# A change to a kernel

A Trainium2 kernel in Tile. Each change is traced through the code before it is run; then its result is given, and at the end why.

## The inputs

From the reference program:

~~~python
D_MODEL = 1024
BATCH = 1
SEQ = 512
DEPTH = 2
N_A_LAYERS = (DEPTH + 1) // 2
N_B_LAYERS = DEPTH - N_A_LAYERS
GDN_HEADS = 8
GDN_HEAD_DIM = 128
GDN_WIDTH = GDN_HEADS * GDN_HEAD_DIM
GDN_CONV = 4
GDN_CHUNK = 64
NSA_HEADS = 16
NSA_GROUPS = 4
NSA_HPG = NSA_HEADS // NSA_GROUPS
NSA_HEAD_DIM = 64
NSA_WIDTH = NSA_HEADS * NSA_HEAD_DIM
CMP_BLOCK = 32
CMP_STRIDE = 16
CMP_HIDDEN = 2 * NSA_HEAD_DIM
SEL_BLOCK = 64
TOP_N = 16
WINDOW = 512
Q_BLOCK = 128
N_BRANCHES = 3
N_KV_PARTS = 2 * N_BRANCHES
REL_BUCKETS = 32
REL_MAX_DIST = 128
MOE_GROUPS = 4
MOE_EXPERTS_PER_GROUP = 4
MOE_EXPERTS = MOE_GROUPS * MOE_EXPERTS_PER_GROUP
MOE_TOP_K = 2
MOE_HIDDEN = 256
DEEPNORM_ALPHA = (2 * DEPTH) ** 0.25
DEEPNORM_BETA = (8 * DEPTH) ** -0.25
LN_EPS = 1e-5
NORM_EPS = 1e-6
NEG_INF = -1e30
kernel_name = 'hybrid_gdn_nsa_hmoe_deepnorm'
~~~

The reference program's inputs, by name, type and shape:

~~~text
x: float32 [1, 512, 1024]
gdn_w_in: float32 [1, 1024, 4112]
gdn_conv_w: float32 [1, 4, 3072]
gdn_a_log: float32 [1, 8]
gdn_dt_bias: float32 [1, 8]
gdn_norm_w: float32 [1, 128]
gdn_w_o: float32 [1, 1024, 1024]
nsa_w_kv: float32 [1024, 1536]
cmp_k_pos: float32 [32, 64]
cmp_k_w1: float32 [2048, 128]
cmp_k_w2: float32 [128, 64]
cmp_v_pos: float32 [32, 64]
cmp_v_w1: float32 [2048, 128]
cmp_v_w2: float32 [128, 64]
nsa_w_in: float32 [1, 1024, 1072]
nsa_w_o: float32 [1, 1024, 1024]
rel_bias: float32 [32, 16]
ln_mix_g: float32 [2, 1024]
ln_mix_b: float32 [2, 1024]
ln_ffn_g: float32 [2, 1024]
ln_ffn_b: float32 [2, 1024]
moe_w_grp: float32 [2, 1024, 4]
moe_b_grp: float32 [2, 4]
moe_w_rt: float32 [2, 1024, 16]
moe_b_rt: float32 [2, 16]
moe_w_gate: float32 [2, 16, 1024, 256]
moe_w_up: float32 [2, 16, 1024, 256]
moe_w_down: float32 [2, 16, 256, 1024]
~~~

## The kernel

This version passes the check below. Parts that the changes do not touch are left out, as marked.

~~~python
import math
from contextlib import ExitStack
import numpy as _np
import concourse.bacc as _bacc
import concourse.bass as bass
import concourse.tile as _tile
from concourse import mybir
from concourse.bass_utils import run_bass_kernel_spmd as _run
F32 = mybir.dt.float32
F32R = mybir.dt.float32r
F16 = mybir.dt.float16
I32 = mybir.dt.int32
AF = mybir.ActivationFunctionType
OP = mybir.AluOpType
AX = mybir.AxisListType
PSUM = bass.MemoryType.PSUM
DRAM = bass.MemoryType.DRAM
T, D, P = 512, 1024, 128
NT, KC = T // P, D // P
GH = 8
NH, NG, HD = 16, 4, 64
E, EG, EH = 16, 4, 256
CAP = T
HOT = 128
ALPHA = 4.0 ** 0.25
NEG = -1e30
SK = 640
NRAW, NRAW2 = 3, 7
def _consts():
    c = {}
    i = _np.arange(P)
    c["ident"] = _np.eye(P)
    c["triu"] = i[:, None] <= i[None, :]
    c["ones"] = _np.ones((P, P))
    s, t = i[:, None], i[None, :]
    c["m1"] = (s // 64 == t // 64) & (s % 64 < 32) & (t % 64 >= 32)
    c["m2"] = (s < 64) & (t >= 64)
    c["striu"] = s < t
    c["iota"] = _np.broadcast_to(t, (P, P))
    z = _np.zeros((P, P))
    z[:, :EG] = EG - _np.arange(EG)
    z[:, EG:EG + E] = HOT * _np.arange(E)
    z[:, EG + E:EG + E + NT] = i[:, None] + P * _np.arange(NT)
    z[:, 32] = i >= 31
    c["misc"] = z
    return c
def _onehot():
    d = _np.arange(-512, 512)
    n = _np.maximum(d, 0)
    nf = _np.maximum(n, 1).astype(_np.float32)
    large = 16 + (_np.log(nf / _np.float32(16)) / _np.float32(math.log(8.0)) * _np.float32(16)).astype(_np.int32)
    b = _np.where(n < 16, n, _np.minimum(large, 31))
    oh = _np.zeros((33, 1024), _np.float32)
    oh[_np.where(d < 0, 32, b), _np.arange(1024)] = 1.0
    return _np.ascontiguousarray(_np.concatenate([oh, oh[:, ::-1]], 1))
_OH = _onehot()
_C = _consts()
_CN = list(_C)
_CST = _np.ascontiguousarray(_np.concatenate([_np.asarray(_C[k], _np.float32) for k in _CN], 1))
class K:
    def __init__(self, ctx, tc, A, out, dbg=None):
        self.ctx, self.tc, self.nc, self.A, self.out, self.dbg = ctx, tc, tc.nc, A, out, dbg or {}
        self.n = 0
        self.cp = ctx.enter_context(self.pool("cp"))
        self.dr = ctx.enter_context(tc.tile_pool(name="dr", bufs=1, space=DRAM))
# ... lines 66 to 68 left out
        self.cst = self.cp.tile([P, len(_CN) * P], F32, name="cst")
        nc.sync.dma_start(self.cst, A["cst"])
        self.c = {k: self.cst[:, i * P:(i + 1) * P] for i, k in enumerate(_CN)}
        self.ident = self.c["ident"]
        m = self.c["misc"]
        self.c["rowok"] = m[:, 32:33]
        self.c["rev"], self.c["ebase"], self.c["tval"] = m[:, :EG], m[:, EG:EG + E], m[:, EG + E:EG + E + NT]
        self.mh = self.cp.tile([P, 4], F32, name="mh")
        nc.gpsimd.memset(self.mh, -0.5)
        self.one = self.cp.tile([P, 1], F32, name="one")
        nc.gpsimd.memset(self.one, 1.0)
    def pool(self, name, side="left"):
        return self.tc.tile_pool(name=name, bufs=1, side=side, reuse_waits="tile")
    def psum(self, name):
        return self.tc.tile_pool(name=name, bufs=1, space=PSUM, reuse_waits="tile")
    def t(self, pool, shape, tag, dt=F32, bufs=None):
        self.n += 1
        return pool.tile(list(shape), dt, name=f"{tag}_{self.n}", tag=tag, **({} if bufs is None else {"bufs": bufs}))
    def bank(self, tag="mm", bufs=2, dt=F32):
        return self.t(self.ps, [P, 512], tag, dt, bufs)
    def raw(self, src, shape):
        i = self.nraw
        self.nraw += 1
        if self.ring == 2 or self.ring == 3 and i % (NRAW + NRAW2) >= NRAW:
            w = self.t(self.wp2, [P, 2048], "raw2", bufs=NRAW2)
        else:
            w = self.t(self.wp, [P, 2048], "raw", bufs=NRAW)
        v = w[:, :shape[0] * shape[1]].rearrange("p (a b) -> p a b", b=shape[1])
        if isinstance(src, list):
            n = P // len(src)
            for i, a in enumerate(src):
                self.nc.sync.dma_start(v[i * n:(i + 1) * n], a)
        else:
            self.nc.sync.dma_start(v, src)
        return v
    def split(self, dst, src, hi="act", lo="pool"):
        nc = self.nc
        h, l = dst
        if hi == "act":
            nc.scalar.copy(h, src)
        elif hi == "dve":
            nc.vector.tensor_copy(h, src)
        if lo == "both":
            n = src.shape[1] // 2
            nc.vector.tensor_tensor(l[:, :n], src[:, :n], h[:, :n], op=OP.subtract)
            nc.gpsimd.tensor_tensor(l[:, n:], src[:, n:], h[:, n:], op=OP.subtract)
            return
        e = nc.vector if lo == "dve" else nc.gpsimd
        e.tensor_tensor(l, src, h, op=OP.subtract)
    def spl(self, pool, src, n, bufs, lo="pool"):
        a, b = src.shape[1:]
        h = self.t(pool, [P, n], "wh", F32R, bufs)[:, :a * b].rearrange("p (a b) -> p a b", b=b)
        l = self.t(pool, [P, n], "wl", F32R, bufs)[:, :a * b].rearrange("p (a b) -> p a b", b=b)
        self.split((h, l), src, "act", lo)
        return h, l
    def mm3(self, ps, a, b, start, stop):
        nc = self.nc
        nc.tensor.matmul(ps, a[0], b[0], start=start, stop=False)
        nc.tensor.matmul(ps, a[0], b[1], start=False, stop=False)
        nc.tensor.matmul(ps, a[1], b[0], start=False, stop=stop)
    def dump(self, name, ap):
        if name in self.dbg:
            self.nc.sync.dma_start(self.dbg[name], ap)
    def load_xT(self, pool):
        nc, A = self.nc, self.A
        x = self.chunks(pool)
        xs = []
        for tt in range(NT // 2):
            r = self.t(self.wp, [P, 2048], "raw", bufs=NRAW).rearrange("p (a b) -> p a b", b=D)
            nc.sync.dma_start(r, A["x"][0, tt * 2 * P:(tt + 1) * 2 * P, :].rearrange("(a p) b -> p a b", p=P))
            xs += [r[:, a, :].rearrange("p (a k) -> p k a", k=KC) for a in range(2)]
        for k in range(KC):
            ps = self.bank(("mm", "kq", "sm", "o")[k % 4])
            for tt in range(NT):
                nc.tensor.transpose(ps[:, tt * P:(tt + 1) * P], xs[tt][:, k, :], self.ident)
            self.split((x[0][k], x[1][k]), ps, "act", "dve")
        return x
    def chunks(self, pool):
        return tuple([self.t(pool, [P, T], n, F32R, KC) for _ in range(KC)] for n in ("xh", "xl"))
    def proj(self, ps, w, x, c0, m):
        for k in range(KC):
            a = (w[0][:, k, c0:c0 + m], w[1][:, k, c0:c0 + m])
            self.mm3(ps, a, (x[0][k], x[1][k]), k == 0, k == KC - 1)
    def proj_raw(self, pool, ps, raw, x):
        for i in range(2):
            w = self.spl(pool, raw[:, 4 * i:4 * i + 4, :], 4 * P, 3, "dve")
            for k in range(4):
                a = (w[0][:, k, :], w[1][:, k, :])
                kk = 4 * i + k
                self.mm3(ps, a, (x[0][kk], x[1][kk]), kk == 0, kk == KC - 1)
    def gdn(self, xp):
        nc, A, tc = self.nc, self.A, self.tc
        g_left = ExitStack()
        gp = g_left.enter_context(self.pool("gp"))
        t = lambda shape, tag, dt=F32, bufs=1: self.t(gp, shape, tag, dt, bufs)
        w_in = A["gdn_w_in"][0].rearrange("(p k) c -> p k c", k=KC)
        cw = t([P, 4, 24], "cw")
        cwr = t([96, P], "cwr")
        nc.sync.dma_start(cwr, A["gdn_conv_w"][0].rearrange("j (c p) -> (j c) p", p=P))
        ps = self.bank("sm", 2)
# ... lines 169 to 181 left out
        x = self.load_xT(xp)
        wab = self.spl(gp, self.raw(w_in[:, :, 4 * D:4 * D + 16], (KC, 16)), 4 * P, 3, "dve")
        ps = self.bank()
        self.proj(ps[:16, :], wab, x, 0, 16)
# ... lines 186 to 195 left out
        ps = self.bank("sm", 2)
# ... lines 197 to 204 left out
        col = lambda tag: t([P, NT, GH], tag)
        gc, ngc, gl, beta, hbeta, nbegc, kd0, egl = (col(n) for n in
                                                    ("gc", "ngc", "gl", "beta", "hbeta", "nbegc", "kd0", "egl"))
        f = lambda a: a.rearrange("p a b -> p (a b)")
        nc.vector.tensor_copy(f(gc), psc[:, 0:32])
        nc.vector.tensor_scalar(f(ngc), psc[:, 0:32], -1.0, None, op0=OP.mult)
        nc.vector.tensor_copy(f(gl), psc[:, 32:64])
        nc.vector.tensor_tensor(f(kd0), f(gl), f(gc), op=OP.subtract)
        nc.scalar.activation(f(kd0), f(kd0), AF.Exp)
        nc.scalar.activation(f(egl), f(gl), AF.Exp)
        nc.scalar.activation(f(nbegc), f(gc), AF.Exp)
        nc.scalar.activation(beta, gb[:, :, 8:16], AF.Exp)
# ... lines 217 to 226 left out
        S = {}
        grp = lambda part, g: self.raw(w_in[:, :, part * D + g * 2 * P: part * D + (g + 1) * 2 * P], (KC, 2 * P))
        pend = []
        def step(n=1):
            for _ in range(n):
                pend[:] = [a for a in pend if next(a, True) is None]
        def heads(part, g0, g1, after):
            for g in range(g0, g1):
                wcol = grp(part, g)
                for hh in range(2):
                    h = 2 * g + hh
                    ps = self.bank()
                    self.proj_raw(gp, ps, wcol[:, :, hh * P:(hh + 1) * P], x)
                    a = after(h, ps)
                    next(a)
                    step()
                    pend.append(a)
        def conv(part, h, ps, dst):
            ci = part * GH + h
            y = dst if dst is not None else t([P, T], "y2", bufs=2)
            nc.scalar.mul(y, ps, cw[:, 3, ci:ci + 1])
            for j in (1, 2, 3):
                nc.vector.scalar_tensor_tensor(y[:, j:], ps[:, :T - j], cw[:, 3 - j, ci:ci + 1], y[:, j:],
                                               op0=OP.mult, op1=OP.add)
            th = t([P, T], "th", bufs=1)
            nc.scalar.activation(th, y, AF.Tanh, scale=0.5)
            nc.vector.scalar_tensor_tensor(y, th, 1.0, y, op0=OP.add, op1=OP.mult)
            return y
        def on_k(h, ps):
            S[h, "k"] = conv(1, h, ps, t([P, T], "k", bufs=GH))
            yield
            yield from self.gdn_k(t, S, h, S[h, "k"], beta, nbegc, kd0, ngc, d_gc, d_br)
        def on_q(h, ps):
            q = conv(0, h, ps, t([P, T], "q", bufs=GH))
            yield
            self.gdn_q(t, S, h, q, d_gc)
        def on_v(h, ps):
            y = conv(2, h, ps, None)
            yield
            pv = self.bank("kq", 2)
            for j in range(NT):
                nc.tensor.transpose(pv[:, j * P:(j + 1) * P], y[:, j * P:(j + 1) * P], self.ident)
            S[h, "vb"] = vb = t([P, NT, P], "vb", bufs=GH + 1)
            nc.vector.tensor_tensor(vb, pv.rearrange("p (a b) -> p a b", b=P),
                                    hbeta[:, :, h:h + 1].to_broadcast([P, NT, P]), op=OP.mult)
# ... lines 272 to 288 left out
        def on_z(h, ps):
            o = S[h, "o"]
            tz = t([P, T], "th", bufs=1)
            nc.scalar.activation(tz, ps, AF.Tanh, scale=0.5)
            z = t([P, T], "y2", bufs=2)
            nc.vector.scalar_tensor_tensor(z, tz, 1.0, ps, op0=OP.add, op1=OP.mult)
            nc.vector.scalar_tensor_tensor(o, z, nw, o, op0=OP.mult, op1=OP.mult)
            yield
# ... lines 297 to 342 left out
        at = t([P, NT, P], "at", bufs=GH)
        nc.vector.tensor_tensor(at, v4(pkk), e3, op=OP.mult)
        nc.gpsimd.tensor_tensor(at, at, v4(brb), op=OP.mult)
# ... lines 346 to 371 left out
    def gdn_base(self, t):
        nc = self.nc
        V = nc.gpsimd
        NI = GH * NT
# ... lines 376 to 382 left out
        X = b32(Xf)
# ... lines 384 to 409 left out
        at = S[h, "at"]
# ... lines 411 to 413 left out
        def mm(l, r):
            ps = self.bank("kq", 2)
            for j in range(NT):
                nc.tensor.matmul(ps[:, j * P:(j + 1) * P], l[:, j, :], r[:, j, :], start=True, stop=True)
            return v4(ps)
# ... lines 419 to 425 left out
        nc.vector.tensor_tensor(at, xdt, mm(y2, xdt), op=OP.subtract)
        S[h, "xt"] = at
    def gdn_state(self, t, S, heads, egl):
# ... lines 429 to 431 left out
        for h in heads:
            pk = self.bank("kq", 2)
            for j in range(NT):
                nc.tensor.transpose(pk[:, j * P:(j + 1) * P], S[h, "k"][:, j * P:(j + 1) * P], self.ident)
# ... lines 436 to 439 left out
        for j in range(NT):
            c = slice(j * P, (j + 1) * P)
            for h in heads:
# ... lines 443 to 455 left out
                if j < NT - 1:
                    ps = self.bank("sm", 2)[:, :P]
                    nc.tensor.matmul(ps, S[h, "kd"][:, j, :], vn, start=True, stop=True)
                    s = t([P, P], "st", bufs=2 * len(heads))
                    if j:
                        nc.vector.scalar_tensor_tensor(s, st[h], egl[:, j, h:h + 1], ps, op0=OP.mult, op1=OP.add)
                    else:
                        nc.vector.tensor_copy(s, ps)
                    st[h] = s
        for h in heads:
# ... lines 466 to 479 left out
            nc.vector.tensor_tensor(o, pc, o, op=OP.mult)
    def vec_bcast(self, pool, src, tag):
        v = self.t(pool, [P, D], tag)
        self.nc.sync.dma_start(v, src.to_broadcast([P, D]))
        return v
    def ln_stats(self, pool, y, half):
        if half == 0:
            self.lns = self.t(pool, [P, 2, 6], "ln_s", bufs=4)
        self.nc.vector.bn_stats(self.lns[:, half, :], y[:, half * 512:(half + 1) * 512])
        return self.lns
    def layer_norm(self, pool, y, stt, g, b, mix):
        nc = self.nc
# ... lines 492 to 494 left out
        nc.vector.tensor_scalar(rs, mv[:, 1:2], 1e-5, None, op0=OP.add)
        nc.gpsimd.tensor_tensor(rs, rs, self.mh[:, 0:1], op=OP.pow)
        if mix:
            nc.vector.scalar_tensor_tensor(mv[:, 3:4], mv[:, 0:1], -1.0, rs, op0=OP.mult, op1=OP.mult)
            nc.scalar.activation(y, y, AF.Identity, bias=mv[:, 3:4], scale=rs)
            nc.gpsimd.tensor_tensor(y, y, g, op=OP.mult)
            nc.vector.tensor_tensor(y, y, b, op=OP.add)
        else:
            nc.vector.scalar_tensor_tensor(y, y, mv[:, 0:1], g, op0=OP.subtract, op1=OP.mult)
            nc.vector.scalar_tensor_tensor(y, y, rs, b, op0=OP.mult, op1=OP.add)
    def w_o_ln(self, pool, wview, x, res, y, g, b, after):
        nc = self.nc
        st = [self.t(pool, [P, 2, 6], "ln_s", bufs=4) for _ in range(NT)]
        for nh in range(2):
            c = slice(nh * 512, (nh + 1) * 512)
            w = [self.spl(self.sp, self.raw(wview(kq, c), (4, 512)), 2048, 3, "both") for kq in range(2)]
            ps = [self.bank("mm", 4) for _ in range(NT)]
            rr = [res(tt, c) for tt in range(NT)]
            def mms(tt, kq):
                m = slice(tt * P, (tt + 1) * P)
                for k in range(4):
                    kk = kq * 4 + k
                    self.mm3(ps[tt], (x[0][kk][:, m], x[1][kk][:, m]), (w[kq][0][:, k, :], w[kq][1][:, k, :]),
                             kk == 0, kk == KC - 1)
            if nh == 0:
                for tt in range(NT):
                    mms(tt, 0)
            for tt in range(NT):
                for kq in range(1 - nh, 2):
                    mms(tt, kq)
                if nh and tt:
                    after(tt - 1)
                nc.vector.scalar_tensor_tensor(y[:, tt, c], rr[tt], ALPHA, ps[tt], op0=OP.mult, op1=OP.add)
                nc.vector.bn_stats(st[tt][:, nh, :], y[:, tt, c])
                if nh:
                    self.layer_norm(pool, y[:, tt, :], st[tt], g, b, False)
        after(NT - 1)
    def moe_prep(self, mp, layer):
        nc, A = self.nc, self.A
        R = {"layer": layer}
        R["w"] = self.t(mp, [P, KC, EG + E], "wgr")
        nc.sync.dma_start(R["w"][:, :, :EG], A["moe_w_grp"][layer].rearrange("(p k) c -> p k c", k=KC))
        nc.sync.dma_start(R["w"][:, :, EG:], A["moe_w_rt"][layer].rearrange("(p k) c -> p k c", k=KC))
        R["b"] = self.t(mp, [P, EG + E], "bgr")
        nc.sync.dma_start(R["b"][:, :EG], A["moe_b_grp"][layer:layer + 1].to_broadcast([P, EG]))
        nc.sync.dma_start(R["b"][:, EG:], A["moe_b_rt"][layer:layer + 1].to_broadcast([P, E]))
        R["M"] = self.t(mp, [P, NT, E], "rM", F16)
        R["tv"] = self.t(mp, [P, 2, NT, E], "rtv", F16)
# ... lines 543 to 547 left out
        R["ids"] = self.bank("ids", 1)
        return R
    def route(self, R, tt, h):
        nc = self.nc
# ... lines 552 to 558 left out
        ps = self.bank("tp", 3)
# ... lines 560 to 562 left out
    def choose(self, mp, R):
        nc = self.nc
        V = nc.vector
        t = lambda shape, tag, dt=F32, bufs=1: self.t(mp, shape, tag, dt, bufs)
        L = R["L"]
        B, B2 = [P, NT, EG], [P, NT, EG, EG]
        G = L[:, :, :EG]
# ... lines 570 to 574 left out
        def first(dst):
            V.tensor_reduce(wm, w[:, 1], axis=AX.X, op=OP.max)
            V.tensor_tensor(dst, w[:, 1], bc(wm), op=OP.is_equal)
# ... lines 578 to 609 left out
        ps = self.bank("tp", 3)
# ... lines 611 to 616 left out
        for i in range(2):
            V.tensor_tensor(pa[:, i], a12[:, i], rank, op=OP.mult)
        sb, sp = R["sbase"], R["spos"]
        V.tensor_reduce(sp, pa, axis=AX.X, op=OP.add)
        for tt in range(NT):
            self.slot_ids(mp, R, tt, 0, R["ids"][:, tt * E:(tt + 1) * E])
# ... lines 623 to 625 left out
        def rest():
            V.tensor_reduce(gsum, w[:, 0], axis=AX.X, op=OP.add)
            V.scalar_tensor_tensor(rg, p2e, 1.0, gsum, op0=OP.add, op1=OP.mult)
            gate = R["gate"]
            V.reciprocal(gate[:, 0], rg)
            V.tensor_tensor(gate[:, 1], p2e, gate[:, 0], op=OP.mult)
            V.tensor_reduce(sb, pb, axis=AX.X, op=OP.add)
            V.scalar_tensor_tensor(R["slot"], sp, HOT - 1.0, sb, op0=OP.min, op1=OP.add)
            V.scalar_tensor_tensor(R["ghot"], sp, float(HOT), gate, op0=OP.is_lt, op1=OP.mult)
        R["rest"] = rest
    def slot_ids(self, pool, R, tt, j, ps):
        nc = self.nc
        for i in range(2):
            o = self.t(pool, [P, P], "oh16", F16, 4)
            sp = R["spos"][:, i, tt:tt + 1]
            if j:
                pj = self.t(pool, [P, 1], "opj", bufs=2)
                nc.vector.tensor_scalar(pj, sp, float(-j * HOT), None, op0=OP.add)
                sp = pj
            nc.vector.tensor_scalar(o, self.iota16, sp, None, op0=OP.is_equal)
            nc.tensor.matmul(ps, o, R["tv"][:, i, tt, :], start=i == 0, stop=i == 1)
    def expert_weights(self, layer, e):
        A = self.A
        pick = (lambda w: w[layer, e]) if isinstance(e, int) else (
            lambda w: w[layer, bass.ds(e, 1)].rearrange("o a b -> (o a) b"))
        src = [pick(A["moe_w_" + n]) for n in ("gate", "up", "down")]
        g = self.raw(src[0].rearrange("(p k) c -> p k c", k=KC), (KC, EH))
        u = self.raw(src[1].rearrange("(p k) c -> p k c", k=KC), (KC, EH))
        d = self.raw(src[2].rearrange("(p j) c -> p j c", j=2), (2, D))
        return g, u, d
    def expert_split(self, raws):
        nc = self.nc
        g, u, d = raws
        gu = []
        for i in range(2):
            h = self.t(self.sp, [P, 2048], "wh", F32R, 3).rearrange("p (a b c) -> p a b c", a=4, b=2)
            l = self.t(self.sp, [P, 2048], "wl", F32R, 3).rearrange("p (a b c) -> p a b c", a=4, b=2)
            for b, w in ((0, g), (1, u)):
                self.split((h[:, :, b, :], l[:, :, b, :]), w[:, 4 * i:4 * i + 4, :], "act",
                           "pool" if b and i else "dve")
            gu.append((h.rearrange("p a b c -> p a (b c)"), l.rearrange("p a b c -> p a (b c)")))
        return gu, self.spl(self.sp, d, 2048, 3)
    def expert(self, ep, ws, idx, d_h, dst):
        nc = self.nc
        gu, dn = ws
        t = lambda shape, tag, dt=F32, bufs=2: self.t(ep, shape, tag, dt, bufs)
        hg = t([P, D], "hg")
        nc.gpsimd.indirect_dma_start(out=hg, out_offset=None, in_=d_h,
                                     in_offset=bass.IndirectOffsetOnAxis(ap=idx, axis=0))
        hv = hg.rearrange("p (a k) -> p k a", k=KC)
        gh, gl = t([P, KC, P], "hgh", F32R), t([P, KC, P], "hgl", F32R)
        for i in range(2):
            ps = self.bank("tp", 3)
            for k in range(4):
                nc.tensor.transpose(ps[:, k * P:(k + 1) * P], hv[:, 4 * i + k, :], self.ident)
            v = ps.rearrange("p (a b) -> p a b", b=P)
            nc.scalar.copy(gh[:, 4 * i:4 * i + 4, :], v)
            nc.vector.tensor_tensor(gl[:, 4 * i:4 * i + 4, :], v, gh[:, 4 * i:4 * i + 4, :], op=OP.subtract)
        yield
        ps = self.bank("mm", 4)
        for k in range(KC):
            h, l = gu[k // 4]
            self.mm3(ps, (gh[:, k, :], gl[:, k, :]), (h[:, k % 4, :], l[:, k % 4, :]), k == 0, k == KC - 1)
            if k == 3:
                yield
        th = t([P, EH], "eth")
        nc.scalar.activation(th, ps[:, :EH], AF.Tanh, scale=0.5)
        hd = t([P, EH], "ehd")
        nc.vector.scalar_tensor_tensor(hd, th, 1.0, ps[:, :EH], op0=OP.add, op1=OP.mult)
        nc.vector.tensor_tensor(hd, hd, ps[:, EH:], op=OP.mult)
        yield
        pt = self.bank("tp", 3)
        hdv = hd.rearrange("p (a j) -> p j a", j=2)
        for j in range(2):
            nc.tensor.transpose(pt[:, j * P:(j + 1) * P], hdv[:, j, :], self.ident)
        dh, dl = t([P, 2, P], "ehh", F32R), t([P, 2, P], "ehl", F32R)
        v = pt[:, :2 * P].rearrange("p (a b) -> p a b", b=P)
        nc.scalar.mul(dh, v, 0.5)
        nc.vector.scalar_tensor_tensor(dl, v, 0.5, dh, op0=OP.mult, op1=OP.subtract)
        yield
        ye = t([P, D], "ye")
        for n in range(2):
            c = slice(n * 512, (n + 1) * 512)
            ps = self.bank("mm", 4)
            for j in range(2):
                self.mm3(ps, (dh[:, j, :], dl[:, j, :]), (dn[0][:, j, c], dn[1][:, j, c]), j == 0, j == 1)
            (nc.scalar.copy if n else nc.vector.tensor_copy)(ye[:, c], ps)
        nc.sync.dma_start(dst, ye)
    def gather(self, d_y, slot):
        y = self.t(self.wp2, [P, 2, D], "raw2", bufs=NRAW2)
        for i in (1, 0):
            self.nc.gpsimd.indirect_dma_start(out=y[:, i], out_offset=None, in_=d_y,
                                              in_offset=bass.IndirectOffsetOnAxis(ap=slot[:, i], axis=0))
        return y
    def combine(self, h, y, gate):
        nc = self.nc
        nc.scalar.mul(y[:, 1], y[:, 1], gate[:, 1])
        nc.gpsimd.tensor_tensor(y[:, 1], y[:, 1], h, op=OP.add)
        nc.vector.scalar_tensor_tensor(h, y[:, 0], gate[:, 0], y[:, 1], op0=OP.mult, op1=OP.add)
    def moe(self, mp, R, h, d_h):
        nc, A, tc = self.nc, self.A, self.tc
        layer = R["layer"]
        ids = self.t(mp, [P, E], "ids")
        nc.vector.tensor_reduce(ids, R["ids"][:, :NT * E].rearrange("p (t e) -> p e t", e=E), axis=AX.X, op=OP.add)
# ... lines 730 to 732 left out
        ps = self.bank("tp", 3)
# ... lines 734 to 737 left out
        nc.vector.tensor_copy(cmi, cm)
        R["y"] = d_y = self.t(self.dr, [E * HOT, D], f"d_y{layer}")
        d_yo = self.t(self.dr, [E * (CAP - HOT), D], f"d_yo{layer}")
        d_io = self.t(self.dr, [P, CAP // HOT, E], f"d_io{layer}", I32)
        with self.pool("ep", "right") as ep:
            X = {}
            def go(e):
                if e in X:
                    next(X[e], None)
            def start(e):
                if e < E:
                    ws = self.expert_split(self.expert_weights(layer, e))
                    X[e] = self.expert(ep, ws, idx[:, e:e + 1], d_h, d_y[e * HOT:(e + 1) * HOT, :])
                    next(X[e])
            start(0)
# ... lines 753 to 759 left out
            self.ring = 1
            R["pre"]()
            self.ring = 2
            n = nc.values_load(cmi[0:1, 0:1], min_val=0, max_val=T)
            with tc.If(n > HOT):
                for j in range(1, CAP // HOT):
                    pi = self.bank("tp", 3)
                    for tt in range(NT):
                        self.slot_ids(ep, R, tt, j, pi[:, tt * E:(tt + 1) * E])
                    f = self.t(ep, [P, E], "of", bufs=2)
                    nc.vector.tensor_reduce(f, pi[:, :NT * E].rearrange("p (t e) -> p e t", e=E), axis=AX.X, op=OP.add)
                    io = self.t(ep, [P, E], "oi", I32, 2)
                    nc.vector.tensor_copy(io, f)
                    nc.sync.dma_start(d_io[:, j, :], io)
                with tc.For_i(0, E, 1) as e:
                    ws = self.expert_split(self.expert_weights(layer, e))
                    for j in range(1, CAP // HOT):
                        io = self.t(ep, [P, 1], "oi1", I32, 2)
                        nc.sync.dma_start(io, d_io[:, j, bass.ds(e, 1)])
                        for _ in self.expert(ep, ws, io, d_h, d_yo[bass.ds(e * (CAP - HOT) + (j - 1) * HOT, HOT), :]):
                            pass
                f8 = lambda a: a.rearrange("p a b -> p (a b)")
                go, so = self.t(ep, [P, 2, NT], "ogo"), self.t(ep, [P, 2, NT], "oso")
                soi = self.t(ep, [P, 2, NT], "osoi", I32)
                nc.vector.tensor_scalar(f8(so), f8(R["spos"]), -float(HOT), 0.0, op0=OP.add, op1=OP.max)
                nc.vector.scalar_tensor_tensor(f8(soi), f8(R["sbase"]), (CAP - HOT) / HOT, f8(so), op0=OP.mult,
                                               op1=OP.add)
                nc.vector.tensor_tensor(f8(go), f8(R["gate"]), f8(R["ghot"]), op=OP.subtract)
                for tt in range(NT):
                    for i in range(2):
                        y = self.t(ep, [P, D], "hg", bufs=2)
                        nc.gpsimd.indirect_dma_start(out=y, out_offset=None, in_=d_yo,
                                                     in_offset=bass.IndirectOffsetOnAxis(ap=soi[:, i, tt:tt + 1], axis=0))
# ... lines 793 to 795 left out
    def moe_finish(self, pool, R, h, g, b, after):
        nc = self.nc
        ys = [self.gather(R["y"], R["slot"][:, :, tt:tt + 1]) for tt in range(NT)]
        for tt in range(NT):
            self.combine(h[:, tt, :], ys[tt], R["ghot"][:, :, tt:tt + 1])
            st = self.t(pool, [P, 2, 6], "ln_s", bufs=2)
            for i in range(2):
                nc.vector.bn_stats(st[:, i, :], h[:, tt, i * 512:(i + 1) * 512])
            self.layer_norm(pool, h[:, tt, :], st, g, b, False)
            after(tt)
    def nsa_bias(self):
        nc, A = self.nc, self.A
        oh = self.t(self.wp, [P, 2048], "raw", bufs=NRAW)[:33, :]
        nc.sync.dma_start(oh, A["oh"])
        self.nraw += 2
        rows = self.t(self.wp, [P, 2048], "raw", bufs=NRAW)
        rel = rows[:33, 1024:1024 + NH]
        nc.gpsimd.memset(rel, NEG)
        nc.sync.dma_start(rel[0:32, :], A["rel_bias"])
        self.tb = tb = self.t(self.cp, [P, NH, 56], "tb")
        ps = self.bank("sm", 2)
        offs = [16 * u - 31 for u in range(8, -7, -1)] + [256]
        for v, o in enumerate(offs):
            nc.tensor.matmul(ps[:, v * NH:(v + 1) * NH], oh[:, 512 + o:512 + o + P], rel, start=True, stop=True)
        nc.gpsimd.memset(tb, NEG)
# ... lines 821 to 835 left out
    def to_T(self, h, xh, xl, tt):
        nc = self.nc
        hv = h.rearrange("p (a k) -> p k a", k=KC)
        m = slice(tt * P, (tt + 1) * P)
        for i in range(2):
            ps = self.bank("tp", 3)
            for k in range(4):
                nc.tensor.transpose(ps[:, k * P:(k + 1) * P], hv[:, 4 * i + k, :], self.ident)
            v = ps.rearrange("p (a b) -> p a b", b=P)
            nc.scalar.copy(xh[:, 4 * i:4 * i + 4, m], v)
            nc.vector.tensor_tensor(xl[:, 4 * i:4 * i + 4, m], v, xh[:, 4 * i:4 * i + 4, m], op=OP.subtract)
    def dup_split(self, dst, lo, src, half, scale=None):
        nc = self.nc
        r = slice(64 * half, 64 * half + 64)
        nc.scalar.copy(dst[0:64, :], src[r, :])
        nc.scalar.copy(dst[64:128, :], src[r, :])
        nc.vector.tensor_tensor(lo, src[r, :], dst[r, :], op=OP.subtract)
    def nsa_raw(self, part):
        return self.raw(self.A["nsa_w_kv"].rearrange("(p k) c -> p k c", k=KC)[:, :, part * 256:(part + 1) * 256],
                        (KC, 256))
    def value_weights(self, raws):
        wv = []
        for i in range(2):
            hh = self.t(self.sp, [P, 2048], "wh", F32R, 3).rearrange("p (a b c) -> p a b c", a=4, b=2)
            ll = self.t(self.sp, [P, 2048], "wl", F32R, 3).rearrange("p (a b c) -> p a b c", a=4, b=2)
            for b in range(2):
                self.split((hh[:, :, b, :], ll[:, :, b, :]), raws[b][:, 4 * i:4 * i + 4, :], "act", "dve")
            wv.append((hh.rearrange("p a b c -> p a (b c)"), ll.rearrange("p a b c -> p a (b c)")))
        return wv
    def values(self, wv, x, v, tt):
        ps = self.bank("mm", 4)
        m = slice(tt * P, (tt + 1) * P)
        for k in range(KC):
            w = wv[k // 4]
            self.mm3(ps, (x[0][k][:, m], x[1][k][:, m]), (w[0][:, k % 4, :], w[1][:, k % 4, :]), k == 0, k == KC - 1)
        self.nc.scalar.copy(v[:, tt, :], ps)
    def nsa_proj(self, np_, cp, x, raw0, v):
        nc, A, tc = self.nc, self.A, self.tc
        N = {"v": v}
        N["kh"] = {(b, g): self.t(np_, [P, T], f"kh{b}{g}", F32R) for b in range(2) for g in range(NG)}
        N["kl"] = {(b, g): self.t(np_, [64, T], f"kl{b}{g}", F32R) for b in range(2) for g in range(NG)}
        N["q"] = [self.t(np_, [P, T], f"q{i}", F32R) for i in range(NH)]
        N["gate"] = self.t(np_, [P, NT, 48], "gate")
        N["kc"] = self.t(np_, [P, NG, 32], "kc")
        N["vc"] = self.t(np_, [P, NG, HD], "vc")
        with self.pool("npp", "right") as pp:
            t = lambda shape, tag, dt=F32, bufs=1: self.t(pp, shape, tag, dt, bufs)
            win = A["nsa_w_in"][0].rearrange("(p k) c -> p k c", k=KC)
            def cmp_in(part, raw):
                w = self.spl(pp, raw, 2048, 2, "both")
                Z = t([P, NG, T], "Z", bufs=2)
                for gp in range(2):
                    ps = self.bank("mm", 3)
                    self.proj(ps, w, x, gp * P, P)
                    for s in range(2):
                        r = ps[64 * s:64 * s + 64, :]
                        nc.scalar.copy(Z[0:64, 2 * gp + s, :], r)
                        nc.vector.tensor_copy(Z[64:128, 2 * gp + s, 0:T - 1], r[:, 1:])
                return Z
            def cmp_mlp(nm, Z):
                w1 = self.raw(A[f"cmp_{nm}_w1"].rearrange("(c p) m -> p c m", p=P), (16, P))
                w2 = t([P, 2, HD], "w2", bufs=2)
                for s in range(2):
# ... lines 899 to 923 left out
                if nm == "k":
                    nc.tensor.matmul(po[:, :P], w2.rearrange("p a b -> p (a b)"), hid.rearrange("p g n -> p (g n)"),
                                     start=True, stop=True)
                    nc.scalar.mul(N["kc"].rearrange("p g n -> p (g n)"), po[:, :P], 0.5)
                else:
                    h4 = t([P, NG, 4, 32], "hid4")
                    nc.vector.tensor_copy(h4, hid.unsqueeze(2).to_broadcast([P, NG, 4, 32]))
# ... lines 931 to 936 left out
            go(mk)
            mv = cmp_mlp("v", cmp_in(1, self.nsa_raw(1)))
            go(mk)
            go(mv)
            for b, part in enumerate((2, 4)):
                w = self.spl(pp, self.nsa_raw(part), 2048, 2, "both")
                for gp in range(2):
                    ps = self.bank("mm", 3)
                    self.proj(ps, w, x, gp * P, P)
                    for s in range(2):
                        self.dup_split(N["kh"][b, 2 * gp + s], N["kl"][b, 2 * gp + s], ps, s)
                    go(mv if gp else mk)
            wgh, wgl = self.spl(pp, self.raw(win[:, :, D:D + 48], (KC, 48)), 2048, 2)
            ps = self.bank("mm", 3)
            self.proj(ps[:48, :], (wgh, wgl), x, 0, 48)
# ... lines 952 to 956 left out
            for gp in range(2):
                rq = [self.raw(win[:, :, (2 * gp + s) * 256:(2 * gp + s + 1) * 256], (KC, 256)) for s in range(2)]
                for jj in range(2):
                    hh = self.t(pp, [P, 2048], "wh", F32R, 2).rearrange("p (k j s d) -> p k j s d", k=KC, j=2, s=2)
                    ll = self.t(pp, [P, 2048], "wl", F32R, 2).rearrange("p (k j s d) -> p k j s d", k=KC, j=2, s=2)
                    for s in range(2):
                        u = rq[s].rearrange("p k (j d) -> p k j d", d=HD)[:, :, 2 * jj:2 * jj + 2, :]
# ... lines 964 to 990 left out
        ps = self.bank("tp", 3)
# ... lines 992 to 997 left out
        ps = self.bank("tp", 3)
# ... lines 999 to 1017 left out
        ps = self.bank("tp", 3)
# ... lines 1019 to 1022 left out
    def nsa_scores(self, ap, N, head, b, i, bias):
# ... lines 1024 to 1026 left out
        W = (i + 1) * P
        WW = max(W, 256)
        m = slice(i * P, (i + 1) * P)
        ps = self.bank("mm", 3)
# ... lines 1031 to 1042 left out
    def nsa_turn(self, s, PT, i):
        nc = self.nc
        ps = self.bank("tp", 3)
        for j in range(i + 1):
            nc.tensor.transpose(ps[:, j * P:(j + 1) * P], s[:, j * P:(j + 1) * P], self.ident)
        e = nc.vector.tensor_copy if i == 2 else nc.scalar.copy
        e(PT[:, 0:i + 1, i * P:(i + 1) * P], ps[:, :(i + 1) * P].rearrange("p (a b) -> p a b", b=P))
    def nsa_attn(self, ap, cp, N, d_rr, oh, ol):
# ... lines 1051 to 1054 left out
        def turn(gp, j, s, b, i):
            head = 4 * (2 * gp + s) + j
            if i == 0:
                PT[head, b] = self.t(ap, [P, NT, T], "PT", bufs=3)
            self.nsa_turn(S.pop((head, b, i)), PT[head, b], i)
        def values(gp, j, s, b, i):
            if i < NT - 1:
                return
            g = 2 * gp + s
            head = 4 * g + j
            if s == 0 and b == 0:
                po[0] = self.bank("o", 2)
            r = slice(64 * s, 64 * s + 64)
            for kb in range(NT):
                nc.tensor.matmul(po[0][r, kb * P:], N["v"][:, kb, b * 256 + g * HD:b * 256 + (g + 1) * HD],
                                 PT[head, b][:, kb, kb * P:], start=b == 0 and kb == 0, stop=False)
            if b == 1:
                nc.tensor.matmul(po[0][r, :], N["vc"][32 * j:32 * j + 32, g, :], N["pc", g][32 * j:32 * j + 32, :],
                                 start=False, stop=True)
                if s == 1:
                    k = gp * 4 + j
                    self.split((oh[k], ol[k]), po[0], "act", "dve")
        lag = [(turn, 2), (values, 4)]
        for n in range(len(steps) + lag[-1][1]):
            if n < len(steps):
                gp, j, s, b, i = steps[n]
                head = 4 * (2 * gp + s) + j
                if n == 24:
                    pc = [self.nsa_cmp(cp, N, g) for g in (2, 3)]
                if 24 <= n < 48 and n % 4 == 0:
                    next(pc[n // 4 % 2], None)
                if b == 0 and i == 0:
                    bias = self.t(ap, [P, T], "bias", bufs=3)
                    nc.sync.dma_start(bias, bass.AP(tensor=d_rr.tensor, offset=d_rr.offset + head * P * SK + 127,
                                                    ap=[[SK - 1, P], [1, T]]))
                S[head, b, i] = self.nsa_scores(ap, N, head, b, i, bias)
            for f, d in lag:
                if 0 <= n - d < len(steps):
                    f(*steps[n - d])
    def run(self):
        nc, tc, A = self.nc, self.tc, self.A
        for n in ("striu", "ones", "iota", "tval"):
            src = self.c[n]
            v = self.t(self.cp, [P, src.shape[1]], n + "16", F16)
            nc.vector.tensor_copy(v, src)
            setattr(self, n + "16", v)
        self.tval = self.tval16
# ... lines 1102 to 1105 left out
        def block(layer, x, wview, res, d_h, xpool, pre):
            m_, mp = ex(self.pool(f"m{layer}"))
            h = self.t(mp, [P, NT, D], "h")
            r2, self.wp2 = ex(self.pool(f"raw2{layer}"))
            self.ring = 3
            s_, self.sp = ex(self.pool(f"sp{layer}"))
            p_, self.ps = ex(self.psum(f"pm{layer}"))
            o_, op = ex(self.pool(f"wo{layer}", "right"))
            g = self.vec_bcast(op, A["ln_mix_g"][layer:layer + 1], "lng")
            b = self.vec_bcast(op, A["ln_mix_b"][layer:layer + 1], "lnb")
            R = self.moe_prep(mp, layer)
            R["pre"], R["tmp"] = pre, op
            def resid(tt, c):
                r = self.t(op, [P, T], "res", bufs=2)
                nc.sync.dma_start(r, res[tt * P:(tt + 1) * P, c])
                return r
            def after(tt):
                nc.sync.dma_start(d_h[tt * P:(tt + 1) * P, :], h[:, tt, :])
                self.route(R, tt, h)
            self.nraw = 0
            self.w_o_ln(op, wview, x, resid, h, g, b, after)
            self.choose(mp, R)
            self.dump(f"h{2 * layer}", h)
            out(o_)
            out(xpool)
            g_, gp = ex(self.pool(f"g2{layer}"))
            g2 = self.vec_bcast(gp, A["ln_ffn_g"][layer:layer + 1], "lng2")
            b2 = self.vec_bcast(gp, A["ln_ffn_b"][layer:layer + 1], "lnb2")
            self.moe(mp, R, h, d_h)
            def close():
                out(p_)
                out(g_)
                out(s_)
                out(r2)
                out(m_)
            return R, h, g2, b2, close
        xp_, xp = ex(self.pool("xp", "right"))
        with self.psum("psg") as self.ps:
            ohl = self.gdn(xp)
        w = A["gdn_w_o"][0].rearrange("(k p) c -> p k c", p=P)
        pre = []
        def prefetch():
            pre.extend(self.nsa_raw(part) for part in (3, 5, 0))
        R, h, g, b, close = block(0, ohl, lambda kq, c: w[:, kq * 4:kq * 4 + 4, c], A["x"][0], d_h0, xp_, prefetch)
        xp_, xp = ex(self.pool("xp1", "right"))
        xt = self.t(xp, [P, KC, T], "xh", F32R), self.t(xp, [P, KC, T], "xl", F32R)
        x = tuple([a[:, k, :] for k in range(KC)] for a in xt)
        v_, vp = ex(self.pool("vp", "right"))
        v = self.t(vp, [P, NT, 512], "v")
        wv = self.value_weights(pre)
        def finish(tt):
            self.to_T(h[:, tt, :], *xt, tt)
            self.values(wv, x, v, tt)
            nc.sync.dma_start(d_h1[tt * P:(tt + 1) * P, :], h[:, tt, :])
        with self.pool("fin0", "right") as fp:
            self.moe_finish(fp, R, h, g, b, finish)
        self.dump("h1", h)
        close()
        with self.pool("n3") as n3, self.pool("ncp") as ncp, self.psum("psn") as self.ps:
            N = self.nsa_proj(n3, ncp, x, pre[2], v)
            xt = self.t(xp, [P, KC, T], "xh", F32R), self.t(xp, [P, KC, T], "xl", F32R)
            x = tuple([a[:, k, :] for k in range(KC)] for a in xt)
            with self.pool("na") as na:
                self.nsa_attn(na, ncp, N, self.d_sk, x[0], x[1])
        out(v_)
        w = A["nsa_w_o"][0].rearrange("(gp s j p) c -> gp s p j c", gp=2, s=2, j=4)
        R, h, g, b, close = block(1, x, lambda kq, c: [w[kq, s, :, :, c] for s in range(2)], d_h1, d_h2, xp_,
                                  lambda: None)
        with self.pool("fin1", "right") as fp:
# ... lines 1175 to 1177 left out
def body(tc, A, out, dbg=None):
    with ExitStack() as ctx:
        K(ctx, tc, A, out, dbg).run()
_INS = ["x", "gdn_w_in", "gdn_conv_w", "gdn_a_log", "gdn_dt_bias", "gdn_norm_w", "gdn_w_o", "nsa_w_kv", "cmp_k_pos",
# ... lines 1182 to 1184 left out
def kernel(**inputs):
    nc = _bacc.Bacc("TRN2", target_bir_lowering=False, num_devices=1)
    arrays, A = {}, {}
    for name, a in [(n, inputs[n]) for n in _INS] + [("cst", _CST), ("oh", _OH)]:
        a = _np.ascontiguousarray(a)
        arrays[f"in_{name}_dram"] = a
        A[name] = nc.dram_tensor(f"in_{name}_dram", a.shape, mybir.dt.from_np(a.dtype), kind="ExternalInput").ap()
    out = nc.dram_tensor("out_0_dram", (1, T, D), F32, kind="ExternalOutput").ap()
    with _tile.TileContext(nc) as tc:
        body(tc, A, out)
    r = _run(nc, [arrays], core_ids=[0])
    return r.results[0]["out_0_dram"]
~~~

## The check

Each version is built for the chip and then run in the instruction-level simulator with its race detector on. The run must end, and the outputs must be finite and agree with the reference within bounds. A version can fail by a data race, a semaphore race, a deadlock, NaN or inf, wrong values, a read of memory that it has not written, or a refusal by the build. The simulator fills memory that was never written with NaN and refuses most reads of bytes that still belong to an earlier tile. Tile gives a tile its slot at its first write; tiles of one tag take their slots in the order in which the code first writes them, while other ready work may be reordered; a deadlock over slots is found when the kernel is built.

## Change 1, to the kernel above

~~~diff
--- before.py
+++ after.py
@@ -25,7 +25,7 @@
 ALPHA = 4.0 ** 0.25
 NEG = -1e30
 SK = 640
-NRAW, NRAW2 = 3, 7
+NRAW, NRAW2, NSP = 3, 9, 4
 def _consts():
     c = {}
     i = _np.arange(P)
@@ -94,7 +94,11 @@
         else:
             w = self.t(self.wp, [P, 2048], "raw", bufs=NRAW)
         v = w[:, :shape[0] * shape[1]].rearrange("p (a b) -> p a b", b=shape[1])
-        if isinstance(src, list):
+        if isinstance(src, tuple):
+            n = shape[0] // len(src)
+            for i, a in enumerate(src):
+                self.nc.sync.dma_start(v[:, i * n:(i + 1) * n], a)
+        elif isinstance(src, list):
             n = P // len(src)
             for i, a in enumerate(src):
                 self.nc.sync.dma_start(v[i * n:(i + 1) * n], a)
@@ -119,6 +123,13 @@
         a, b = src.shape[1:]
         h = self.t(pool, [P, n], "wh", F32R, bufs)[:, :a * b].rearrange("p (a b) -> p a b", b=b)
         l = self.t(pool, [P, n], "wl", F32R, bufs)[:, :a * b].rearrange("p (a b) -> p a b", b=b)
+        self.split((h, l), src, "act", lo)
+        return h, l
+    def spl2(self, src, lo):
+        sh = src.shape[1:]
+        h, l = (self.t(self.sp, [P, 1024], n, F32R, NSP).rearrange("p (a b) -> p a b", b=sh[-1]) for n in ("wh", "wl"))
+        if len(sh) == 3:
+            h, l = (a.rearrange("p (a c) b -> p a c b", a=sh[0]) for a in (h, l))
         self.split((h, l), src, "act", lo)
         return h, l
     def mm3(self, ps, a, b, start, stop):
@@ -507,14 +518,17 @@
         st = [self.t(pool, [P, 2, 6], "ln_s", bufs=4) for _ in range(NT)]
         for nh in range(2):
             c = slice(nh * 512, (nh + 1) * 512)
-            w = [self.spl(self.sp, self.raw(wview(kq, c), (4, 512)), 2048, 3, "both") for kq in range(2)]
+            w = []
+            for kq in range(2):
+                r = self.raw(wview(kq, c), (4, 512))
+                w += [self.spl2(r[:, 2 * i:2 * i + 2, :], "pool" if i else "dve") for i in range(2)]
             ps = [self.bank("mm", 4) for _ in range(NT)]
             rr = [res(tt, c) for tt in range(NT)]
             def mms(tt, kq):
                 m = slice(tt * P, (tt + 1) * P)
                 for k in range(4):
                     kk = kq * 4 + k
-                    self.mm3(ps[tt], (x[0][kk][:, m], x[1][kk][:, m]), (w[kq][0][:, k, :], w[kq][1][:, k, :]),
+                    self.mm3(ps[tt], (x[0][kk][:, m], x[1][kk][:, m]), [a[:, kk % 2, :] for a in w[kk // 2]],
                              kk == 0, kk == KC - 1)
             if nh == 0:
                 for tt in range(NT):
@@ -649,22 +663,15 @@
         pick = (lambda w: w[layer, e]) if isinstance(e, int) else (
             lambda w: w[layer, bass.ds(e, 1)].rearrange("o a b -> (o a) b"))
         src = [pick(A["moe_w_" + n]) for n in ("gate", "up", "down")]
-        g = self.raw(src[0].rearrange("(p k) c -> p k c", k=KC), (KC, EH))
-        u = self.raw(src[1].rearrange("(p k) c -> p k c", k=KC), (KC, EH))
-        d = self.raw(src[2].rearrange("(p j) c -> p j c", j=2), (2, D))
-        return g, u, d
+        g, u = (a.rearrange("(p k) c -> p k c", k=KC) for a in src[:2])
+        gu = [self.raw((g[:, 4 * i:4 * i + 4, :], u[:, 4 * i:4 * i + 4, :]), (KC, EH)) for i in range(2)]
+        return gu, self.raw(src[2].rearrange("(p j) c -> p j c", j=2), (2, D))
     def expert_split(self, raws):
-        nc = self.nc
-        g, u, d = raws
         gu = []
-        for i in range(2):
-            h = self.t(self.sp, [P, 2048], "wh", F32R, 3).rearrange("p (a b c) -> p a b c", a=4, b=2)
-            l = self.t(self.sp, [P, 2048], "wl", F32R, 3).rearrange("p (a b c) -> p a b c", a=4, b=2)
-            for b, w in ((0, g), (1, u)):
-                self.split((h[:, :, b, :], l[:, :, b, :]), w[:, 4 * i:4 * i + 4, :], "act",
-                           "pool" if b and i else "dve")
-            gu.append((h.rearrange("p a b c -> p a (b c)"), l.rearrange("p a b c -> p a (b c)")))
-        return gu, self.spl(self.sp, d, 2048, 3)
+        for i in range(4):
+            r = raws[0][i // 2].rearrange("p (a b) c -> p a b c", a=2)
+            gu.append(self.spl2(r[:, :, i % 2 * 2:i % 2 * 2 + 2, :], "pool" if i == 2 else "dve"))
+        return gu, [self.spl2(raws[1][:, j:j + 1, :], "dve" if j else "pool") for j in range(2)]
     def expert(self, ep, ws, idx, d_h, dst):
         nc = self.nc
         gu, dn = ws
@@ -684,8 +691,7 @@
         yield
         ps = self.bank("mm", 4)
         for k in range(KC):
-            h, l = gu[k // 4]
-            self.mm3(ps, (gh[:, k, :], gl[:, k, :]), (h[:, k % 4, :], l[:, k % 4, :]), k == 0, k == KC - 1)
+            self.mm3(ps, (gh[:, k, :], gl[:, k, :]), [a[:, :, k % 2, :] for a in gu[k // 2]], k == 0, k == KC - 1)
             if k == 3:
                 yield
         th = t([P, EH], "eth")
@@ -708,7 +714,7 @@
             c = slice(n * 512, (n + 1) * 512)
             ps = self.bank("mm", 4)
             for j in range(2):
-                self.mm3(ps, (dh[:, j, :], dl[:, j, :]), (dn[0][:, j, c], dn[1][:, j, c]), j == 0, j == 1)
+                self.mm3(ps, (dh[:, j, :], dl[:, j, :]), [a[:, 0, c] for a in dn[j]], j == 0, j == 1)
             (nc.scalar.copy if n else nc.vector.tensor_copy)(ye[:, c], ps)
         nc.sync.dma_start(dst, ye)
     def gather(self, d_y, slot):
@@ -772,8 +778,9 @@
                     nc.vector.tensor_copy(io, f)
                     nc.sync.dma_start(d_io[:, j, :], io)
                 with tc.For_i(0, E, 1) as e:
-                    ws = self.expert_split(self.expert_weights(layer, e))
+                    raws = self.expert_weights(layer, e)
                     for j in range(1, CAP // HOT):
+                        ws = self.expert_split(raws)
                         io = self.t(ep, [P, 1], "oi1", I32, 2)
                         nc.sync.dma_start(io, d_io[:, j, bass.ds(e, 1)])
                         for _ in self.expert(ep, ws, io, d_h, d_yo[bass.ds(e * (CAP - HOT) + (j - 1) * HOT, HOT), :]):
@@ -854,20 +861,13 @@
         return self.raw(self.A["nsa_w_kv"].rearrange("(p k) c -> p k c", k=KC)[:, :, part * 256:(part + 1) * 256],
                         (KC, 256))
     def value_weights(self, raws):
-        wv = []
-        for i in range(2):
-            hh = self.t(self.sp, [P, 2048], "wh", F32R, 3).rearrange("p (a b c) -> p a b c", a=4, b=2)
-            ll = self.t(self.sp, [P, 2048], "wl", F32R, 3).rearrange("p (a b c) -> p a b c", a=4, b=2)
-            for b in range(2):
-                self.split((hh[:, :, b, :], ll[:, :, b, :]), raws[b][:, 4 * i:4 * i + 4, :], "act", "dve")
-            wv.append((hh.rearrange("p a b c -> p a (b c)"), ll.rearrange("p a b c -> p a (b c)")))
-        return wv
+        return [self.spl2(raws[i // 2].rearrange("p (a b) c -> p a b c", a=2)[:, :, i % 2 * 2:i % 2 * 2 + 2, :], "dve")
+                for i in range(4)]
     def values(self, wv, x, v, tt):
         ps = self.bank("mm", 4)
         m = slice(tt * P, (tt + 1) * P)
         for k in range(KC):
-            w = wv[k // 4]
-            self.mm3(ps, (x[0][k][:, m], x[1][k][:, m]), (w[0][:, k % 4, :], w[1][:, k % 4, :]), k == 0, k == KC - 1)
+            self.mm3(ps, (x[0][k][:, m], x[1][k][:, m]), [a[:, :, k % 2, :] for a in wv[k // 2]], k == 0, k == KC - 1)
         self.nc.scalar.copy(v[:, tt, :], ps)
     def nsa_proj(self, np_, cp, x, raw0, v):
         nc, A, tc = self.nc, self.A, self.tc
@@ -1145,7 +1145,10 @@
         w = A["gdn_w_o"][0].rearrange("(k p) c -> p k c", p=P)
         pre = []
         def prefetch():
-            pre.extend(self.nsa_raw(part) for part in (3, 5, 0))
+            wkv = A["nsa_w_kv"].rearrange("(p k) c -> p k c", k=KC)
+            for i in range(2):
+                pre.append(self.raw(tuple(wkv[:, 4 * i:4 * i + 4, p * 256:(p + 1) * 256] for p in (3, 5)), (KC, 256)))
+            pre.append(self.nsa_raw(0))
         R, h, g, b, close = block(0, ohl, lambda kq, c: w[:, kq * 4:kq * 4 + 4, c], A["x"][0], d_h0, xp_, prefetch)
         xp_, xp = ex(self.pool("xp1", "right"))
         xt = self.t(xp, [P, KC, T], "xh", F32R), self.t(xp, [P, KC, T], "xl", F32R)
~~~

### Trace

1. The diff, hunk by hunk.
 - Constants: NRAW2 goes 7→9 and NSP=4 is new. This touches tag "raw2" and the ring modulus in `raw`.
 - `raw`: a tuple source fills dim 1 in pieces.
 - `spl2`: new; it makes [P,1024] F32R tiles "wh"/"wl" in `self.sp`, 4 slots each.
 - `w_o_ln`: four half tiles per nh instead of two full ones; the `mms` indices change.
 - `expert_weights`/`expert_split`: gate and up are packed by k half; four gu tiles and two dn tiles.
 - `expert`: the rhs of the gate/up matmul and of the down matmul.
 - Overflow loop: `expert_split(raws)` moves inside the j loop.
 - `value_weights`/`values`: four `spl2` tiles; rhs views.
 - `prefetch`: parts 3 and 5 packed by k half, then part 0.

2. Space. Old: "raw2" 7 × 8192 = 57344 B, "wh"+"wl" 6 × 8192 = 49152 B, together 106496 B per partition. New: 9 × 8192 = 73728 and 8 × 4096 = 32768, together 106496 B. Both pools open and close together in `block`, so there is no growth.

3. `raw` with a tuple. Shape is (8,256), so v is [P,8,256] and n = 8//2 = 4. Piece 0 fills v[:,0:4], piece 1 fills v[:,4:8]. Each source is [128,4,256], the same shape. All 2048 elements are written before any split reads them. NSA's output weights still arrive as a list of two and take the `elif` branch.

4. Ring. The modulus is now 12, with i%12 of 0..2 in "raw" and 3..11 in "raw2". `w_o_ln` takes i=0..3, and expert 0 takes i=4..6, all in "raw2". Could `prefetch` run short? It takes three tiles with `self.ring = 1`, exactly NRAW=3. Earlier holders of "raw" are released by their splits, which do not depend on the prefetch. `gather` takes four of nine "raw2" slots.

5. `w_o_ln`. r is [P,4,512] and `r[:, 2*i:2*i+2, :]` is [P,2,512]. `spl2` has sh=(2,512), gives h as [P,2,512], and the three-dim branch is skipped. w has entries 0..3. kk=0 reads w[0] row 0, kk=3 reads w[1] row 1, kk=7 reads w[3] row 1. Entry q holds rows 2q and 2q+1, so the match holds. At nh=0 the four tiles fill the four slots. At nh=1 tile 4 waits for tile 0, whose last reader is `mms(3,0)` of nh=0; that needs only tiles 0 and 1 and its bank. No cycle.

6. Expert indexing. raws[0][0] holds gate k 0..3 then up k 0..3; raws[0][1] holds k 4..7. The view is [P,2,4,256]. Tile t takes raw t//2 and inner rows (t%2)*2 onward, so k = 2t and 2t+1. For t=0 that is 0,1; t=1 gives 2,3; t=3 gives 6,7. Matmul k uses `gu[k // 2]` and `k % 2`: k=5 picks t=2, row 1, which is k=5. The rhs [P,2,256] is gate then up, so ps[:, :EH] stays gate and ps[:, EH:] stays up.

7. `spl2` with three dims: sh=(2,2,256). [P,1024] becomes [P,4,256], then [P,2,2,256] with a=2, equal in shape to the source. The copy is on ScalarE and the subtract on VectorE or GpSimd, all in SBUF. Three free dims fit the 4-D tensor layout that the Trainium skill's SBUF page gives for an operand.

8. Is rhs `a[:, :, k % 2, :]` legal? Free steps are 512 and 1 with counts 2 and 256, 512 columns, one 2 KiB output bank. The partition step is one row in dim 0, as the skill's SBUF page requires. Output is 2-D [P,512] against a 3-D rhs of equal element count. A builder check on rank, not only count, would be the one exposure here; no printed line shows such a check.

9. Down weights. `raws[1][:, j:j+1, :]` is [P,1,1024], h is [P,1,1024], and `a[:, 0, c]` is [P,512]. Row j pairs with `dh[:, j, :]`. Correct.

10. Slots in the expert pipeline: six tiles per expert through four slots. Expert 0 takes 0..5. Tile 4 (dn0) waits for tile 0, whose readers are matmuls k=0,1. They need gu[0] and hgh/hgl, which come from the gather and transposes, not from dn. The blocked ScalarE copy does not stop the later `nc.scalar.copy(gh…)`, since other ready work may be reordered. Tile 5 waits for tile 1 (k=2,3). No cycle within an expert.

11. Between experts. Tile 6 (gu0 of e+1) waits for tile 2, and tile 7 for tile 3. Can the down of e wait on the gate matmuls k≥4 of e+1? It needs two "mm" banks. If gate(e+1) was emitted first, its bank is opened by k=0, which needs only tile 6, and three of four banks suffice. `pt` and `ehh` of e precede those of e+1.

12. Deeper overlap, with gate(e+2) emitted before down(e), would close a cycle through "mm" order. The calls in `moe` are partly left out. This overlap is likely absent.

13. Overflow loop. If one split served j=1..3, tile 4 would wait for gu0's reader at j=3 while the down of j=1 needs tile 4. The diff puts `ws = self.expert_split(raws)` inside j, so gu0 is released after its own gate matmuls. The three raws stay alive over three j's, well under nine slots, and `ring = 2` keeps them off the prefetched "raw" tiles.

14. Value weights. pre[0] holds parts 3 and 5 for k 0..3, pre[1] for k 4..7. Four tiles take four slots and stay live until `values` at tt=3. No other "wh" write falls between, as `moe_finish` does not touch `self.sp`. Columns come out part 3 then part 5, as before. pre[2] is still `nsa_raw(0)`, passed to `nsa_proj`.

15. Weighing. Space is equal to the byte, every index maps to the same weights, and the accumulation order over k is unchanged. The riskiest access is the first write of dn tiles into slots of gu tiles; `gu[k // 2]` matmuls that need no dn close it, and in the loop the moved `expert_split(raws)` line does. What remains is the rank of the strided rhs and the hidden lines of `moe`. The forecast is a pass.

Verdict before the run: it passes the check (chance of passing: 84 in 100).

### Result

The version passed the check.

## Why change 1 passed

A near version deadlocked:

~~~text
DeadlockException: Deadlock detected!
Tile wh_1398_5607 (needed by I-5609, InstTensorCopy from kernel.py::112) is waiting for a slot of tag 'wh' of pool 'sp0' (bufs=4); all of that tag's slots are held by wh_1390_5591, wh_1392_5595, wh_1394_5599, wh_1396_5603.
If the tiles on a line above must be live at the same time, raise bufs= for their tag or give some of them another tag.
  line 1195, in kernel: with _tile.TileContext(nc) as tc:
~~~

From that version to this one:

~~~diff
--- before.py
+++ after.py
@@ -779,6 +779,7 @@
                     nc.sync.dma_start(d_io[:, j, :], io)
                 with tc.For_i(0, E, 1) as e:
-                    ws = self.expert_split(self.expert_weights(layer, e))
+                    raws = self.expert_weights(layer, e)
                     for j in range(1, CAP // HOT):
+                        ws = self.expert_split(raws)
                         io = self.t(ep, [P, 1], "oi1", I32, 2)
                         nc.sync.dma_start(io, d_io[:, j, bass.ds(e, 1)])
~~~

The easiest place to break is the `tc.For_i` overflow loop. `expert_split` makes six "wh"/"wl" pairs, four from gate/up and two from down, through `NSP` = 4 slots each. The line that keeps this right is `ws = self.expert_split(raws)` inside `for j in range(1, CAP // HOT)`, so each split serves one call of `self.expert`. The fifth pair (first down half) waits for `gu[0]`, whose last matmuls are k=0,1 of the same j, and those need no down weight.

The near version split once for j=1..3. `gu[0]` was then still to be read by the gate matmuls of j=3. Their "mm" bank is first written after the two banks of j=1's down product, by the stated rule that tiles of one tag are first written in code order. That product reads the fifth pair, so the cycle closes. The message fits: `wh_1398_5607` waits while `wh_1390_5591` to `wh_1396_5603` hold all four slots. Names step by two, as h and l alternate, so `wh_1398` is the fifth. It names only the slot wait; the "mm" leg comes from the code and that rule, and is likely.

The first kernel also split once per e, but needed three pairs in three slots, so nothing waited within an expert.

On a chip. No chip run of this version is shown, and a pass in the simulator leaves that open.

The trace in hindsight. Step 13 decided it, and step 10 supports it. Step 13 gave the right cycle but left out the link from j=3's gate back to j=1's down: the first-write order of "mm".

Step 10: "whose readers are matmuls k=0,1" is incomplete for the wh tile. The subtract in `split` reads `h` as well; it needs no down weight, so the conclusion stands.

Step 4: "all in "raw2"" is true of i=4..6. If it is meant to cover i=0..3 too, it is false, since 0, 1 and 2 are in "raw" and only 3 is in "raw2".

Steps 11 and 12 rest on left-out lines of `moe`. The result settles them for this schedule, and settles the rank doubt in step 8 for the build.

To carry over. When a change cuts tiles finer so that one call makes more of a tag than there are slots, check whether a held tile is still to be read by a later pass that must follow the reader of the waiting tile, counting the first-write order of the PSUM tag.
